# A change to a kernel

A Trainium2 kernel in raw Bass. Each change is traced through the code before it is run; then its result is given, and at the end why.

## The inputs

From the reference program:

~~~python
D_MODEL = 1024
BATCH = 1
SEQ = 2048
DEPTH = 2
GRID_W = 64
CTX_LEN = 256
HEAD_DIM = 64
N_Q_HEADS = 12
N_KV_HEADS = 4
Q_PER_KV = N_Q_HEADS // N_KV_HEADS
ATTN_W = N_Q_HEADS * HEAD_DIM
KV_W = N_KV_HEADS * HEAD_DIM
ROPE_THETA = 10000.0
ROPE_PAIRS = HEAD_DIM // 4
Q_BLOCK = 128
N_FGROUPS = 4
FGROUP_W = 64
FNET_W = N_FGROUPS * FGROUP_W
EVEN_MIX_W = ATTN_W + FNET_W
EVEN_IN_W = 2 * ATTN_W + 2 * KV_W + 2 * FNET_W
EVEN_SPLITS = [ATTN_W, 2 * ATTN_W, 2 * ATTN_W + KV_W, 2 * ATTN_W + 2 * KV_W, 2 * ATTN_W + 2 * KV_W + FNET_W]
MLSTM_HEADS = 4
MLSTM_HEAD_DIM = 256
MLSTM_W = MLSTM_HEADS * MLSTM_HEAD_DIM
CHUNK = 128
N_GATES = 4 * MLSTM_HEADS
ODD_IN_W = 5 * MLSTM_W + N_GATES
ODD_SPLITS = [MLSTM_W, 2 * MLSTM_W, 3 * MLSTM_W, 4 * MLSTM_W, 5 * MLSTM_W]
N_EVEN = (DEPTH + 1) // 2
N_ODD = DEPTH // 2
ALPHA = (2.0 * DEPTH) ** 0.25
BETA = (8.0 * DEPTH) ** -0.25
EPS = 1e-6
kernel_name = 'hybrid_gqa_fnet_mlstm_prefix_dit'
_drawn_inputs = setup_inputs
def setup_inputs(seed: int = 0) -> dict:
    key = jax.random.key(seed)
    ks = jax.random.split(key, 17)
    nrm = lambda k, shape, std: jax.random.normal(k, shape, jnp.float32) * std
    lin = jnp.linspace(3.0, 6.0, MLSTM_HEADS, dtype=jnp.float32)
    zer = jnp.zeros((MLSTM_HEADS,), jnp.float32)
    gate_base = jnp.concatenate([zer, lin, zer, lin])
    return {
        'x': nrm(ks[0], (BATCH, SEQ, D_MODEL), 1.0),
        'c': nrm(ks[1], (BATCH, D_MODEL), 1.0),
        'ctx': nrm(ks[2], (BATCH, CTX_LEN, D_MODEL), 1.0),
        'c_ctx': nrm(ks[3], (D_MODEL,), 1.0),
        'ada_w': nrm(ks[4], (DEPTH, D_MODEL, 3 * D_MODEL), 0.5 * D_MODEL ** -0.5),
        'ada_b': nrm(ks[5], (DEPTH, 3 * D_MODEL), 0.02),
        'post_ln_gain': 1.0 + nrm(ks[6], (DEPTH, D_MODEL), 0.02),
        'post_ln_bias': nrm(ks[7], (DEPTH, D_MODEL), 0.02),
        'even_w_in': nrm(ks[8], (N_EVEN, D_MODEL, EVEN_IN_W), D_MODEL ** -0.5),
        'even_q_gain': 1.0 + nrm(ks[9], (N_EVEN, HEAD_DIM), 0.02),
        'even_k_gain': 1.0 + nrm(ks[10], (N_EVEN, HEAD_DIM), 0.02),
        'even_f_gain': 1.0 + nrm(ks[11], (N_EVEN, N_FGROUPS, FGROUP_W), 0.02),
        'even_w_fmix': nrm(ks[12], (N_EVEN, N_FGROUPS, FGROUP_W, FGROUP_W), FGROUP_W ** -0.5),
        'even_w_out': nrm(ks[13], (N_EVEN, EVEN_MIX_W, D_MODEL), BETA * EVEN_MIX_W ** -0.5),
        'odd_w_in': nrm(ks[14], (N_ODD, D_MODEL, ODD_IN_W), D_MODEL ** -0.5),
        'odd_gate_bias': gate_base + nrm(ks[15], (N_ODD, N_GATES), 0.1),
        'odd_w_out': nrm(ks[16], (N_ODD, MLSTM_W, D_MODEL), BETA * MLSTM_W ** -0.5),
    }
def setup_inputs(seed=0):
    import zlib
    import numpy as np
    out = dict(_drawn_inputs(seed))
    spreads = {}
    factors = {'even_q_gain': 8.0, 'even_k_gain': 8.0, 'even_f_gain': 21.807}
    for name, (base, spread) in spreads.items():
        noise = np.random.default_rng([zlib.crc32(name.encode()), seed]).standard_normal(out[name].shape)
        drawn = base * np.exp(spread * noise) if base else spread * noise
        out[name] = __import__('jax').numpy.asarray(drawn.astype(out[name].dtype))
    for name, factor in factors.items():
        out[name] = (out[name] * factor).astype(out[name].dtype)
    return out
~~~

## The kernel

This version passes the check below. Parts that the changes do not touch are left out, as marked.

~~~python
from contextlib import ExitStack
import numpy as np
import concourse.bass as bass
from concourse import mybir
F32 = mybir.dt.float32
F32R = mybir.dt.float32r
ALU = mybir.AluOpType
ACT = mybir.ActivationFunctionType
AX = mybir.AxisListType
P = 128
D = 1024
KD = D // P
# ... lines 13 to 15 left out
CT = CTX // P
# ... lines 17 to 20 left out
QPK = NQ // NKV
# ... lines 22 to 34 left out
class Memory:
# ... lines 36 to 39 left out
    def ps(self, name, shape=(P, 512)):
        return self.stack.enter_context(self.nc.psum_tensor(name, list(shape), F32))
    def sem(self, name, count=None):
        new = [self.nc.alloc_semaphore(name if count is None else f"{name}{i}") for i in range(count or 1)]
        self.sems += new
        return new[0] if count is None else new
# ... lines 46 to 56 left out
class Steps:
    def __init__(self, eng, sem, base=0):
        self.eng, self.sem, self.base, self.n = eng, sem, base, 0
# ... lines 60 to 62 left out
    def wait(self):
        self.eng.wait_ge(self.sem, self.base + self.n)
def modulation(nc, m, a, s, keep):
# ... lines 66 to 92 left out
    with nc.Block() as block:
# ... lines 94 to 105 left out
        def _(act):
            act.wait_ge(small, 64)
            nc.scalar.activation(sil[:], ct[:], ACT.Silu).then_inc(silu_done, 1)
            for n, (l, src, h) in enumerate(rows):
# ... lines 110 to 159 left out
def normalised(nc, m, layer, x_src, mod, h_hi, h_lo, first, count, ident):
# ... lines 161 to 174 left out
    hi_done, lo_done, ready = m.sem(tag + "hi", 2), m.sem(tag + "lo", 2), m.sem(tag + "ready")
    with nc.Block() as block:
# ... lines 177 to 183 left out
        def _(dve):
# ... lines 185 to 197 left out
            def modulate(n, p, v):
                dve.wait_ge(mcol_done, n + 1)
                dve.wait_ge(tr_done[p], v + 1)
                dve.wait_ge(lo_done[p], v)
# ... lines 202 to 217 left out
        def _(pool):
# ... lines 219 to 226 left out
            def low_part(n, p, v):
                pool.wait_ge(hi_done[p], v + 1)
                nc.gpsimd.tensor_tensor(h_lo[:, :, n, :], hf[:, p], h_hi[:, :, n, :].bitcast(F32), ALU.subtract).then_inc(lo_done[p], 1)
# ... lines 230 to 238 left out
        def _(act):
            act.wait_ge(ready, 1)
            nc.scalar.activation(warm[:], half[:], ACT.Identity).then_inc(warm_done, 1)
            with act.Fori(0, count // 2) as v:
                for p in range(2):
                    act.wait_ge(mcol_done, 2 * v + p + 1)
                    act.wait_ge(tr_done[p], v + 1)
                    act.wait_ge(lo_done[p], v)
                    for k in range(KD // 2, KD):
                        ins = nc.scalar.activation(hf[:, p, k, :], tp[p][:, k // 4, (k % 4) * P:(k % 4 + 1) * P],
                                                   ACT.Identity, bias=mcol[:, p, 0, k:k + 1], scale=mcol[:, p, 1, k:k + 1])
# ... lines 250 to 267 left out
def projected(nc, m, tag, w_src, out, h_hi, h_lo, wbuf, chunks, first, tiles, gates=None):
# ... lines 269 to 273 left out
    w_ld, hi_done, lo_done = m.sem(tag + "w_ld"), m.sem(tag + "w_hi"), m.sem(tag + "w_lo")
# ... lines 275 to 277 left out
    if gates is not None:
# ... lines 279 to 281 left out
        spans = [(t0, min(4, nt - t0)) for t0 in range(0, nt, 4)]
# ... lines 283 to 288 left out
    with nc.Block() as block:
# ... lines 290 to 300 left out
        def _(act):
# ... lines 302 to 304 left out
            def load(c, v, p):
                act.wait_ge(lo_done, c)
# ... lines 307 to 312 left out
        def _(pool):
            def split(c, v, p):
                pool.wait_ge(w_ld, 16 * c + 16)
                pool.wait_ge(hi_done, c + 1)
                nc.gpsimd.tensor_tensor(wlo[:, p], wst[:], whi[:, p].bitcast(F32), ALU.subtract).then_inc(lo_done, 1)
            over_chunks(pool, split)
        @block.vector
        def _(dve):
            if gates is not None:
# ... lines 322 to 325 left out
                for i, (t0, n) in enumerate(spans):
                    dve.wait_ge(g_mm, i + 1)
                    nc.vector.tensor_scalar(graw[:, (first + t0) * P:(first + t0 + n) * P], gacc[i % 2][:, 0:n * P], gbias[:], None, ALU.add).then_inc(g_out, 1)
# ... lines 329 to 339 left out
        def _(pe):
            if gates is not None:
                pe.wait_ge(g_split, 2)
                for i, (t0, n) in enumerate(spans):
                    if i >= 2:
                        pe.wait_ge(g_out, i - 1)
                    for k in range(KD):
                        mm = split_mm(nc, gacc[i % 2][:, 0:n * P], wg_hi[:, k, :], wg_lo[:, k, :],
                                      h_hi[:, k, t0:t0 + n, :].rearrange("p t n -> p (t n)"), h_lo[:, k, t0:t0 + n, :].rearrange("p t n -> p (t n)"),
                                      k == 0, k == KD - 1)
                    mm.then_inc(g_mm, 1)
            def products(c, v, p):
                pe.wait_ge(lo_done, c + 1)
# ... lines 353 to 359 left out
def projections(nc, m, a, s, keep, layer, graw):
    ncols = (W0_COLS, W1_COLS)[layer]
    x_src, w_src, out = ((a["x"], a["w0"], s["proj0"]), (s["x1"], a["w1"], s["proj1"]))[layer]
    for part, (first, count) in enumerate(PARTS):
# ... lines 364 to 386 left out
def wait(eng, sem, base, n):
    if not (isinstance(n, int) and n <= 0):
        eng.wait_ge(sem, base + n)
def heads(nc, m, a, s, keep, kres, vres):
# ... lines 391 to 411 left out
    hi_done, lo_done = m.sem("hd_hi_done"), m.sem("hd_lo_done")
# ... lines 413 to 415 left out
    with nc.Block() as block:
# ... lines 417 to 464 left out
                    nc.gpsimd.tensor_tensor(rs[:], ss[:], eps[:], ALU.add).then_inc(ready, 1)
                    pool.wait_ge(ready, n + 3)
                    nc.gpsimd.tensor_tensor(rs[:], rs[:], half[:], ALU.pow).then_inc(rs_done, 1)
                    pool.wait_ge(nrm_done, n + 1)
                    pool.wait_ge(rot_done, n)
                    for i in range(2):
                        nc.gpsimd.tensor_tensor(prod[:, 2 + i], nrm[:, :, 32:64], rope[:, p, 1 - i, :].unsqueeze(1).broadcast_to([P, NHD, 32]), ALU.mult).then_inc(prod_done, 1)
        @block.vector
        def _(dve):
            dve.wait_ge(const, 32)
            nc.vector.tensor_scalar(gq[:], gq[:], float(HD) ** 0.5, None, ALU.mult).then_inc(const, 1)
            nc.vector.tensor_scalar(gf[:], gf[:], float(HD) ** 0.5, None, ALU.mult).then_inc(const, 1)
            dve.wait_ge(const, 34)
            with dve.Fori(0, NT // 2) as v:
                for p in range(2):
                    n = 2 * v + p
                    K = 5
                    c = Steps(dve, chain, n * K)
                    dve.wait_ge(sq_done, n + 1)
                    nc.vector.tensor_reduce(ss[:], sq[:].rearrange("p (h d) -> p h d", d=HD), AX.X, ALU.add).then_inc(ss_done, 1)
                    dve.wait_ge(rs_done, n + 1)
                    dve.wait_ge(prod_done, 2 * n)
                    c.did(nc.vector.tensor_tensor(nrm[:], raw[:, p, 0:bq].rearrange("p (h d) -> p h d", d=HD), rs[:, 0:NHD].unsqueeze(2).broadcast_to([P, NHD, HD]), ALU.mult))
                    c.wait()
                    nc.vector.tensor_tensor(nrm[:], nrm[:], gq[:].rearrange("p (h d) -> p h d", d=HD), ALU.mult).then_inc(nrm_done, 1)
                    dve.wait_ge(un_stored[p], 16 * v)
                    c.did(nc.vector.tensor_tensor(un[:, p].rearrange("p (h d) -> p h d", d=HD), raw[:, p, C_U:C_GATE].rearrange("p (h d) -> p h d", d=HD),
                                                  rs[:, C_U // HD:].unsqueeze(2).broadcast_to([P, FW // HD, HD]), ALU.mult))
                    dve.wait_ge(nrm_done, n + 1)
                    for i in range(2):
                        c.did(nc.vector.tensor_tensor(prod[:, i], nrm[:, :, 0:32], rope[:, p, i, :].unsqueeze(1).broadcast_to([P, NHD, 32]), ALU.mult))
                    c.wait()
                    nc.vector.tensor_tensor(un[:, p], un[:, p], gf[:], ALU.mult).then_inc(un_done, 1)
                    dve.wait_ge(prod_done, 2 * n + 2)
                    c.did(nc.vector.tensor_tensor(rot[:, p, :, 0:32], prod[:, 0], prod[:, 2], ALU.subtract))
                    nc.vector.tensor_tensor(rot[:, p, :, 32:64], prod[:, 1], prod[:, 3], ALU.add).then_inc(rot_done, 1)
                    assert c.n == K
                    dve.wait_ge(hi_done, 3 * n + 1)
                    nc.vector.tensor_tensor(vres[:, n, :, HD:P], raw[:, p, C_V:C_U].rearrange("p (h d) -> p h d", d=HD), vres[:, n, :, 0:HD].bitcast(F32), ALU.subtract).then_inc(raw_used[p], 1)
                    dve.wait_ge(hi_done, 3 * n + 3)
                    dve.wait_ge(rot_done, n + 1)
                    nc.vector.tensor_tensor(parts[:, 0:NQ, HD:P], rot[:, p, 0:NQ, :], parts[:, 0:NQ, 0:HD].bitcast(F32), ALU.subtract).then_inc(lo_done, 1)
                    for i in range(2):
                        nc.vector.tensor_tensor(parts[:, NHD:, i * HD:(i + 1) * HD], rot[:, p, NQ:NHD, :], parts[:, NQ:NHD, 0:HD].bitcast(F32), ALU.subtract).then_inc(lo_done, 1)
                    for g in (1, 3):
                        dve.wait_ge(tr_done[g], n + 1)
                        src = tp[g][:].rearrange("p (h n) -> p h n", n=P)
                        dst = qt[:, p, 4 * g:4 * g + 4, :] if g < 3 else kres[:, 4 * (g - 3):4 * (g - 3) + 4, bass.ds(n * P, P)]
                        nc.vector.tensor_copy(dst, src).then_inc(tr_out[g], 1)
        @block.tensor
        def _(pe):
            with pe.Fori(0, NT // 2) as v:
                for p in range(2):
                    n = 2 * v + p
                    pe.wait_ge(lo_done, 3 * n + 3)
                    for g in range(NGR):
                        pe.wait_ge(tr_out[g], n)
                        for i in range(4):
                            tr = nc.tensor.transpose(tp[g][:, i * P:(i + 1) * P], parts[:, 4 * g + i, :].bitcast(F32), ident[:])
                        tr.then_inc(tr_done[g], 1)
def attention(nc, m, a, s, keep, kres, vres, tag, q0, nq, nk):
    groups = [(4 * b, min(4, nk - 4 * b)) for b in range((nk + 3) // 4)]
    G, M = len(groups), QPK * nq
    V = M // 2
    q = m.sb(tag + "q", [P, 2, P], F32R)
    e = m.sb(tag + "e", [P, 2, nk * P])
    e_hi = m.sb(tag + "e_hi", [P, nk, 2, P], F32R)
    e_lo = m.sb(tag + "e_lo", [P, nk, 2, P], F32R)
    vcur = m.sb(tag + "vcur", [P, nk, P], F32R)
    mx = m.sb(tag + "mx", [P, G + 1])
    nbias = m.sb(tag + "nbias", [P, 2])
    esum = m.sb(tag + "esum", [P, 2, G])
    tot = m.sb(tag + "tot", [P, 2])
    rden = m.sb(tag + "rden", [P, 2])
    ot = m.sb(tag + "ot", [P, 2, P])
    o = m.sb(tag + "o", [P, 2, HD])
    fold = m.sb(tag + "fold", [P, P])
    sc = [m.ps(tag + f"sc{b}") for b in range(G)]
    tp = [m.ps(tag + f"tp{i}") for i in range(2)]
    acc = m.ps(tag + "acc")
# ... lines 545 to 556 stand in the diff
            before(g)
            for p in range(2):
                body(g, p, p, 0)
            if V > 2:
                with eng.Fori(1, V - 1) as v:
                    for p in range(2):
                        body(g, 2 * v + p, p, v)
            for p in range(2):
                body(g, M - 2 + p, p, V - 1)
            after(g)
    none = lambda g: None
    fixed = lambda i: isinstance(i, int)
    is_last = lambda i: fixed(i) and i == M - 1
    in_first = lambda i: fixed(i) and i < 2
    with nc.Block() as block:
        @block.sync
        def _(sp):
            sp.dma_start(fold[:], a["fold"]).then_inc(fold_ld, 16)
            def load(g, i, p):
                sp.dma_start(q[:, p, :].bitcast(F32), s["q"][QPK * g + i // nq, i % nq + q0]).then_inc(q_ld[p], 16)
            def store(g, i, p):
                sp.wait_ge(o_done, g * M + i + 1)
                sp.dma_start(s["attn"][bass.ds((i % nq + q0) * P, P), bass.ds((QPK * g + i // nq) * HD, HD)], o[:, p, :]).then_inc(stored[p], 16)
            def before(g):
                for p in range(2):
                    load(g, p, p)
            def body(g, i, p, v):
                if not (fixed(i) and i >= M - 2):
                    sp.wait_ge(s_done, (g * M + i + 1) * G)
                    load(g, i + 2, p)
                if p == 1 and not in_first(i):
                    for k in range(2):
                        store(g, i - 3 + k, k)
            def after(g):
                for k in range(2):
                    store(g, M - 2 + k, k)
            over_heads(sp, before, body, after)
            for p in range(2):
                sp.wait_ge(stored[p], 16 * V * NKV)
        @block.scalar
        def _(act):
            def hi(g, i, p, v, b):
                t0, w = groups[b]
                act.wait_ge(t_done, (g * M + i) * G + b + 1)
                wait(act, pv_done, (g * V + v - 1) * G, b + 1 if not in_first(i) else 0)
                nc.scalar.activation(e_hi[:, t0:t0 + w, p, :], tp[(p * G + b) % 2][:, 0:w * P].rearrange("p (t n) -> p t n", n=P), ACT.Copy).then_inc(hi_done, 1)
            def out(g, v):
                act.wait_ge(pv_done, (g * V + v + 1) * G)
# ... lines 605 to 621 stand in the diff
            dve.wait_ge(fold_ld, 16)
            def maximum(g, i, b):
                dve.wait_ge(s_done, (g * M + i) * G + b + 1)
                nc.vector.reduce_max(mx[:, b:b + 1], sc[b][:, 0:groups[b][1] * P], AX.X).then_inc(mx_done, 1)
            def bias(g, i, p):
                n = (g * M + i) * (G + 1)
                dve.wait_ge(mx_done, n + G)
                nc.vector.reduce_max(mx[:, G:G + 1], mx[:, 0:G], AX.X).then_inc(mx_done, 1)
                dve.wait_ge(mx_done, n + G + 1)
                nc.vector.tensor_scalar(nbias[:, p:p + 1], mx[:, G:G + 1], -scale, None, ALU.mult).then_inc(bias_done, 1)
            def lo(g, i, p, b):
# ... lines 633 to 647 stand in the diff
            def before(g):
                nc.vector.tensor_copy(vcur[:], vres[:, 0:nk, g, :].bitcast(F32)).then_inc(v_done, 1)
                for b in range(G):
# ... lines 651 to 665 stand in the diff
            pe.wait_ge(fold_ld, 16)
            def scores(g, i, p, v, b):
                t0, w = groups[b]
                if b == 0:
                    pe.wait_ge(q_ld[p], 16 * (g * V + v + 1))
                wait(pe, e_done, (g * M + i - 1) * G, b + 1 if not (fixed(i) and i == 0) else 0)
                for k in range(2):
                    mm = nc.tensor.matmul(sc[b][:, 0:w * P], q[:, p, :], kres[:, g + NKV * k, t0 * P:(t0 + w) * P], start=(k == 0), stop=(k == 1))
                mm.then_inc(s_done, 1)
# ... lines 675 to 681 stand in the diff
            def values(g, v, b):
                t0, w = groups[b]
                pe.wait_ge(lo_done, (g * M + 2 * v + 1) * G + b + 1)
                if b == 0:
                    pe.wait_ge(v_done, g + 1)
                    pe.wait_ge(o_done, g * M + 2 * v)
                for t in range(t0, t0 + w):
                    nc.tensor.matmul(acc[:, 0:2 * P], vcur[:, t, :], e_hi[:, t].rearrange("p a n -> p (a n)"), start=(t == 0), stop=False)
                    mm = nc.tensor.matmul(acc[:, 0:2 * P], vcur[:, t, :], e_lo[:, t].rearrange("p a n -> p (a n)"), start=False, stop=(t == nk - 1))
                mm.then_inc(pv_done, 1)
            def folded(g, v):
                pe.wait_ge(ot_done, g * V + v + 1)
                for p in range(2):
                    mm = nc.tensor.matmul(acc[:, (2 + p) * P:(3 + p) * P], ot[:, p, :], fold[:], start=True, stop=True)
                mm.then_inc(fold_done, 1)
            def before(g):
# ... lines 698 to 715 stand in the diff
def fourier(nc, m, a, s, keep):
    jobs = ((0, CT, "dft_ctx"), (CT, LT, "dft_lat"))
    H = LT // 2
    u = m.sb("fo_u", [P, NT, FW])
    ev, od = m.sb("fo_ev", [P, H - 1, FW]), m.sb("fo_od", [P, H - 1, FW])
    z = m.sb("fo_z", [P, H + 1 + 2, 3, FW])
    tabs = [m.sb("fo_" + name, [P, 2, R, P]) for _, R, name in jobs]
    head_tab, mix = m.sb("fo_head", [P, 2, P]), m.sb("fo_mix", [P, 2, P])
    g12 = m.sb("fo_g", [P, 2, 2, P])
    yt = m.sb("fo_yt", [P, 2, 4, P])
    o = m.sb("fo_o", [P, 2, FW])
    pg, py, po = m.ps("fo_pg"), [m.ps(f"fo_py{i}") for i in range(2)], [m.ps(f"fo_po{i}") for i in range(2)]
    ld, chain, z_done = m.sem("fo_ld"), m.sem("fo_chain"), m.sem("fo_z_done")
    g_mm, g_done = m.sem("fo_g_mm"), m.sem("fo_g_done")
    y_mm, y_out, o_mm, o_out, stored = m.sem("fo_y_mm"), m.sem("fo_y_out"), m.sem("fo_o_mm"), m.sem("fo_o_out"), m.sem("fo_stored", 2)
    outs = [(j, R, r, (H + 1 + r if j == 0 else min(r, R - r)), j == 1 and r > H) for j, (_, R, _) in enumerate(jobs) for r in range(R)]
    with nc.Block() as block:
        @block.sync
        def _(sp):
            sp.dma_start(head_tab[:], a["dft_head"].rearrange("c p n -> p c n")).then_inc(ld, 16)
            sp.dma_start(mix[:], a["fmix"].rearrange("c p n -> p c n")).then_inc(ld, 16)
            sp.dma_start(u[:], s["un"].rearrange("(t p) n -> p t n", p=P)).then_inc(ld, 16)
            for tab, (_, _, name) in zip(tabs, jobs):
                sp.dma_start(tab[:], a[name]).then_inc(ld, 16)
            for n, (j, R, r, _, _) in enumerate(outs):
                sp.wait_ge(o_out, n + 1)
                rows = s["four"][0:CTX] if j == 0 else s["four"][CTX:T]
                sp.dma_start(rows.rearrange("(m r) c -> r m c", r=R)[r], o[:, n % 2, :]).then_inc(stored[n % 2], 16)
            for i in range(2):
                sp.wait_ge(stored[i], 16 * (len(outs) // 2))
        @block.vector
        def _(dve):
            dve.wait_ge(ld, 80)
            c = Steps(dve, chain)
            c.did(nc.vector.tensor_tensor(z[:, H + 1, 0, :], u[:, 0], u[:, 1], ALU.add))
            c.did(nc.vector.tensor_tensor(z[:, H + 2, 0, :], u[:, 0], u[:, 1], ALU.subtract))
            x = u[:, CT:]
            c.did(nc.vector.tensor_tensor(ev[:], x[:, 1:H], x[:, LT - 1:H:-1], ALU.add))
            c.did(nc.vector.tensor_tensor(od[:], x[:, 1:H], x[:, LT - 1:H:-1], ALU.subtract))
            for r in range(H + 1):
                c.did(nc.vector.tensor_tensor(z[:, r, 0, :], x[:, 0], x[:, H], ALU.add if r % 2 == 0 else ALU.subtract))
            c.did(nc.vector.memset(z[:, 0:H + 1:H, 1:3, :], 0.0))
            for i in range(1, H):
                c.wait()
                for r in range(H + 1):
                    co = float(np.cos(2 * np.pi * ((i * r) % LT) / LT))
                    c.did(nc.vector.scalar_tensor_tensor(z[:, r, 0, :], ev[:, i - 1], co, z[:, r, 0, :], ALU.mult, ALU.add))
                for r in range(1, H):
                    si = -float(np.sin(2 * np.pi * ((i * r) % LT) / LT))
                    if i == 1:
                        c.did(nc.vector.tensor_scalar(z[:, r, 1, :], od[:, 0], si, None, ALU.mult))
                    else:
                        c.did(nc.vector.scalar_tensor_tensor(z[:, r, 1, :], od[:, i - 1], si, z[:, r, 1, :], ALU.mult, ALU.add))
            c.wait()
            nc.vector.tensor_scalar(z[:, 1:H, 2, :], z[:, 1:H, 1, :], -1.0, None, ALU.mult).then_inc(z_done, 1)
            for n in range(len(outs)):
                dve.wait_ge(o_mm, n + 1)
                if n >= 2:
                    dve.wait_ge(stored[n % 2], 16 * (n // 2))
                nc.vector.tensor_copy(o[:, n % 2, :], po[n % 2][:, 0:FW]).then_inc(o_out, 1)
        @block.scalar
        def _(act):
            act.wait_ge(g_mm, 1)
            nc.scalar.activation(g12[:], pg[:].rearrange("p (c h n) -> p c h n", c=2, h=2), ACT.Copy).then_inc(g_done, 1)
            for n in range(len(outs)):
                act.wait_ge(y_mm, n + 1)
                if n >= 2:
                    act.wait_ge(o_mm, n - 1)
                nc.scalar.activation(yt[:, n % 2], py[n % 2][:].rearrange("p (c n) -> p c n", c=4), ACT.Copy).then_inc(y_out, 1)
        @block.tensor
        def _(pe):
            pe.wait_ge(ld, 80)
            for c in range(2):
                for h in range(2):
                    mm = nc.tensor.matmul(pg[:, (2 * c + h) * P:(2 * c + h + 1) * P], head_tab[:, c, :], mix[:, h, :], start=True, stop=True)
            mm.then_inc(g_mm, 1)
            pe.wait_ge(z_done, 1)
            def mixed(n):
                pe.wait_ge(y_out, n + 1)
                if n == 0:
# ... lines 796 to 802 left out
            for n, (j, R, r, slot, conj) in enumerate(outs):
# ... lines 804 to 806 left out
                re, im, nim = (z[:, slot, i, :] for i in range(3))
                if conj:
                    im, nim = nim, im
                for h in range(2):
                    cols = slice(h * P, (h + 1) * P)
                    for c, terms in enumerate((((re, co), (im, si)), ((re, si), (nim, co)))):
# ... lines 813 to 815 left out
                        for i, (lhs, rhs) in enumerate(terms):
# ... lines 817 to 821 left out
def mixer_out(nc, m, a, s, keep, layer, out):
    L0 = layer == 0
    tag = f"mo{layer}_"
    t0 = 0 if L0 else CT
    N = NT - t0
# ... lines 827 to 845 left out
    sg_done, tr_done, hi_done, lo_done = m.sem(tag + "sg_done"), m.sem(tag + "tr"), m.sem(tag + "hi"), m.sem(tag + "lo")
# ... lines 847 to 850 left out
    def over_turns(eng, before, body, after=None):
# ... lines 852 to 861 left out
    def tile(fn, n, p, v, step):
        q = (p + step) % 2
        w = v + (p + step - q) // 2
        if not isinstance(n, int) or 0 <= n + step < N:
            fn(n + step, q, w)
    first = lambda n: isinstance(n, int) and n == 0
    with nc.Block() as block:
        @block.sync
        def _(sp):
# ... lines 871 to 874 left out
            def inputs(n, p, v):
                sp.wait_ge(y_done[p], v)
                rows = bass.ds((n + t0) * P, P)
# ... lines 878 to 885 left out
            def residual(n, p, v):
                sp.wait_ge(x_used[p], v)
                sp.dma_start(x[:, p, :], x_src[bass.ds((n + t0) * P, P), :]).then_inc(x_ld[p], 16)
# ... lines 889 to 900 left out
        def _(act):
            act.wait_ge(const, 16 * (4 if L0 else 3))
            fn = ACT.Silu if L0 else ACT.Sigmoid
            def gates(n, p, v):
# ... lines 905 to 907 left out
                nc.scalar.activation(sg[:], ins[:, p, NIN // 2:NIN, :], fn).then_inc(sg_done, 1)
# ... lines 909 to 953 left out
        def _(dve):
# ... lines 955 to 961 left out
            def post(n, p, v):
# ... lines 963 to 973 left out
                c.wait()
# ... lines 975 to 978 left out
                c.wait()
# ... lines 980 to 995 left out
            def low_part(n, p, v):
                dve.wait_ge(hi_done, n + 1)
                nc.vector.tensor_tensor(y_lo[:, p], tp[p][:].rearrange("p a (k n) -> p (a k) n", n=P), y_hi[:, p].bitcast(F32), ALU.subtract).then_inc(lo_done, 1)
# ... lines 999 to 1008 left out
        def _(pe):
            def products(n, p):
                if first(n):
                    pe.wait_ge(w_lo, 2)
                pe.wait_ge(lo_done, n + 1)
# ... lines 1014 to 1019 left out
            def turned(n, p, v):
                pe.wait_ge(y_done[p], v + 1)
                if not (isinstance(n, int) and n < 2):
                    pe.wait_ge(lo_done, n - 1)
                for k in range(KD):
                    tr = nc.tensor.transpose(tp[p][:, k // 4, (k % 4) * P:(k % 4 + 1) * P], y[:, p, k * P:(k + 1) * P], keep["ident"][:])
                tr.then_inc(tr_done, 1)
            def body(n, p, v):
                tile(turned, n, p, v, 1)
                products(n, p)
            over_turns(pe, lambda: turned(0, 0, 0), body)
    m.end()
def gate_rows(nc, m, a, keep, graw, mrow, cols, dec):
    R = NR
# ... lines 1034 to 1037 left out
    tot, amax, tot_t, amax_t, m_t, m_in_t, m_in, m_last = (small(n) for n in ("tot", "amax", "tot_t", "amax_t", "m_t", "m_in_t", "m_in", "m_last"))
# ... lines 1039 to 1046 left out
    blocks = [(i, t0, min(4, NT - t0)) for i in range(2) for t0 in range(0, NT, 4)]
    ch = lambda ap: ap.rearrange("p (c n) -> p c n", n=P)
    bc = lambda ap: ap.unsqueeze(2).broadcast_to([R, NT, P])
    with nc.Block() as block:
# ... lines 1051 to 1058 left out
        def _(act):
            nc.scalar.activation(tmp[:], graw[64:64 + R, :], ACT.Abs).then_inc(s_done, 1)
            act.wait_ge(s_done, 1)
            nc.scalar.activation(tmp[:], tmp[:], ACT.Exp, scale=-1.0).then_inc(s_done, 1)
            act.wait_ge(s_done, 2)
            nc.scalar.activation(tmp[:], tmp[:], ACT.Ln, bias=1.0).then_inc(s_done, 1)
            for n, (dst, sc) in enumerate(((arrs[0][64:64 + R, :], 1.0), (arrs[1][0:R, :], 1.0), (arrs[1][64:64 + R, :], -1.0), (decr[0:R, :], 1.0))):
                act.wait_ge(diff_done, n + 1)
                nc.scalar.activation(dst, dst, ACT.Exp, scale=sc).then_inc(s_done, 1)
        @block.vector
        def _(dve):
            c = Steps(dve, v_done)
            def do(ins):
                c.did(ins)
                c.wait()
# ... lines 1074 to 1088 left out
            for dst, src in ((tot, cum), (amax, cmax)):
                do(V.tensor_copy(dst[FW_, :], src[FW_, P - 1::P]))
                do(V.tensor_copy(dst[BW_, :], src[BW_, 0::P]))
            for dst, src in ((tot_t, tot), (amax_t, amax)):
# ... lines 1093 to 1111 left out
            for n, (i, t0, w) in enumerate(blocks):
                dve.wait_ge(tr_done, n + 1)
                src = tp[n % 2][:, 0:w * P].rearrange("p (t g r) -> p t g r", g=4, r=32)
                for t in range(w):
                    V.tensor_copy(cols[:, t0 + t, i], src[:, t, :, 0:MH]).then_inc(tr_out, 1)
# ... lines 1117 to 1119 left out
        def _(pe):
            out_n = 0
            for n, (i, t0, w) in enumerate(blocks):
                if n == 0:
                    pe.wait_ge(scaled, 1)
                if i == 1 and t0 == 0:
# ... lines 1126 to 1128 left out
                for t in range(w):
                    tr = nc.tensor.transpose(tp[n % 2][:, t * P:(t + 1) * P], arrs[i][:, (t0 + t) * P:(t0 + t + 1) * P], keep["ident"][:])
# ... lines 1131 to 1136 left out
def mlstm(nc, m, a, s, keep, mrow, cols, dec):
    VC = MD + 2
# ... lines 1139 to 1147 left out
    inter, total = m.sb("ml_inter", [P, 2, VC]), m.sb("ml_total", [P, 2, VC])
# ... lines 1149 to 1156 left out
    col_done, tr_done, tr_out, sc_mm, mx_mm = (m.sem("ml_" + x) for x in ("col", "tr", "tr_out", "sc", "mx"))
    dw_done, sw_done, in_mm, st_mm, up_mm, vw_done = (m.sem("ml_" + x) for x in ("dw", "sw", "in", "st", "up", "vw"))
    inter_done, total_done, den_done, h_done, up_half, up_done = (m.sem("ml_" + x) for x in ("inter", "total", "den", "h", "up_half", "up_done"))
# ... lines 1160 to 1165 left out
    with nc.Block() as block:
# ... lines 1167 to 1186 left out
        def _(pool):
            nc.gpsimd.memset(vb[:, :, :, :, MD:MD + 1], 1.0).then_inc(ready, 1)
            nc.gpsimd.memset(vb[:, :, :, :, MD + 1:VC], 0.0).then_inc(ready, 1)
            def weighted(u, base, ldv, cv):
# ... lines 1191 to 1193 left out
                wait(pool, up_mm, base, u - 1)
# ... lines 1195 to 1211 left out
        def _(act):
            with act.Fori(0, TURNS) as v:
# ... lines 1214 to 1218 left out
                def decays(u):
# ... lines 1220 to 1223 left out
                    nc.scalar.activation(dw[:, u % 2, :], pmx[:, 0:P], ACT.Exp, bias=ccol[:, p, d, 0, d, hh:hh + 1], scale=-1.0).then_inc(dw_done, 1)
                def from_state(u):
# ... lines 1226 to 1228 left out
                    nc.scalar.activation(inter[:, u % 2, :], pst[:, 0:VC], ACT.Copy, scale=ccol[:, p, d, 1, d, hh:hh + 1]).then_inc(inter_done, 1)
# ... lines 1230 to 1238 left out
        def _(dve):
# ... lines 1240 to 1245 left out
            def update(u, base, cv):
# ... lines 1247 to 1250 left out
                for k, sem in enumerate((up_half, up_done)):
# ... lines 1252 to 1257 left out
            with dve.Fori(0, TURNS) as v:
# ... lines 1259 to 1267 left out
                def outputs(u):
# ... lines 1269 to 1272 left out
                    V.tensor_tensor(total[:, u % 2, :], pin[:, 0:VC], inter[:, u % 2, :], ALU.add).then_inc(total_done, 1)
                    dve.wait_ge(total_done, b + u + 1)
                    c = Steps(dve, den_done, 3 * (b + u))
                    x = total[:, u % 2, MD:MD + 1]
                    c.did(V.scalar_tensor_tensor(den[:, 0:1], x, -1.0, x, ALU.mult, ALU.max))
                    c.wait()
                    c.did(V.tensor_tensor(den[:, 1:2], den[:, 0:1], ccol[:, p, d, 1, 2 + d, hh:hh + 1], ALU.max))
                    c.wait()
                    c.did(V.reciprocal(den[:, 2:3], den[:, 1:2]))
                    c.wait()
                    if hh == 0:
                        dve.wait_ge(stored[d][p], 16 * v)
                    V.tensor_scalar(h[:, d, p, hh * MD:(hh + 1) * MD], total[:, u % 2, 0:MD], den[:, 2:3], None, ALU.mult).then_inc(h_done, 1)
# ... lines 1286 to 1293 left out
        def _(pe):
# ... lines 1295 to 1305 left out
            with pe.Fori(0, TURNS) as v:
                b = NU * v
                def turned(u):
                    p, d, hh = U[u]
                    pe.wait_ge(ld[d][p], 48 * v + 80)
                    pe.wait_ge(tr_out, b + max(u - 1, 0))
                    for k, src in enumerate((qb, qb, kb, kb)):
                        x = nc.tensor.transpose(tp[u % 2][:, k * P:(k + 1) * P], src[:, d, p, hh * MD + (k % 2) * P:hh * MD + (k % 2 + 1) * P], keep["ident"][:])
                    x.then_inc(tr_done, 1)
# ... lines 1315 to 1334 left out
                turned(0)
                for u in range(NU):
                    if u + 1 < NU:
                        turned(u + 1)
# ... lines 1339 to 1373 left out
def tables():
    t = {"ident": np.eye(P)}
    t["fold"] = np.concatenate([np.concatenate([np.eye(HD)] * 2), np.zeros((P, P - HD))], 1)
# ... lines 1377 to 1385 left out
        R = length // P
# ... lines 1387 to 1400 left out
def program(nc, a, out):
    m = Memory(nc)
    dram = lambda name, shape: nc.dram_tensor(name, list(shape), F32, kind="Internal").ap()
# ... lines 1404 to 1461 left out
~~~

## The check

Each version is built for the chip and then run in the instruction-level simulator with its race detector on. The run must end, and the outputs must be finite and agree with the reference within bounds. A version can fail by a data race, a semaphore race, a deadlock, NaN or inf, wrong values, a read of memory that it has not written, or a refusal by the build. The simulator fills memory that was never written with NaN and refuses most reads of bytes that still belong to an earlier tile.

## Change 1, to the kernel above

~~~diff
--- before.py
+++ after.py
@@ -545,12 +545,21 @@
     fold_ld, v_done = m.sem(tag + "fold_ld"), m.sem(tag + "v")
     q_ld, s_done, mx_done, bias_done = m.sem(tag + "q_ld", 2), m.sem(tag + "s"), m.sem(tag + "mx"), m.sem(tag + "bias")
     e_done, t_done, hi_done, lo_done = m.sem(tag + "e"), m.sem(tag + "t"), m.sem(tag + "hi"), m.sem(tag + "lo")
-    pv_done, r_done, ot_done, fold_done = m.sem(tag + "pv"), m.sem(tag + "r"), m.sem(tag + "ot"), m.sem(tag + "fold")
+    pv_done, ot_done, fold_done = m.sem(tag + "pv"), m.sem(tag + "ot"), m.sem(tag + "fold")
+    tot_done, rden_done = m.sem(tag + "tot"), m.sem(tag + "rden")
     o_done, stored = m.sem(tag + "o"), m.sem(tag + "stored", 2)
     scale = HD ** -0.5
-    own = {b + 2: b for b in range(G - 2)}
-    later = {i: b for i, b in enumerate(range(max(G - 2, 0), G))}
-    OUT_AT, FOLD_AT, NORM_AT = min(2, G - 1), min(3, G - 1), G - 1
+    T_LAG, H_LAG, L_LAG = (1, 2, 2) if G > 2 else (0, 0, 0)
+    if G > 2:
+        OWN, BEFORE = {(1, G - 1): [0], (1, G): [1]}, {(0, 0): [2], (0, 2): [3], (0, G): list(range(4, G))}
+        OUT_AT, FOLD_AT, NORM_AT = (1, 0), (1, 1), (1, 2)
+    else:
+        OWN, BEFORE = {(1, G): list(range(G))}, {}
+        OUT_AT = FOLD_AT = NORM_AT = (0, 0)
+    def lagging(fn, lag, slot):
+        for b in range(G):
+            if min(b + lag, G) == slot:
+                fn(b)
     def over_heads(eng, before, body, after):
         with eng.Fori(0, NKV) as g:
             eng.wait_ge(o_done, g * M)
@@ -605,17 +614,17 @@
                 nc.scalar.activation(ot[:], acc[:, 0:2 * P].rearrange("p (t n) -> p t n", n=P), ACT.Copy).then_inc(ot_done, 1)
             def body(g, i, p, v):
                 act.wait_ge(bias_done, g * M + i + 1)
-                for b, (t0, w) in enumerate(groups):
-                    wait(act, t_done, (g * M + i - 2) * G, b + 1 if not in_first(i) else 0)
-                    if b == 0 and not in_first(i):
-                        act.wait_ge(r_done, 2 * (g * M + i - 1))
-                    nc.scalar.activation(e[:, p, t0 * P:(t0 + w) * P], sc[b][:, 0:w * P], ACT.Exp, bias=nbias[:, p:p + 1], scale=scale,
-                                         accum_out=esum[:, p, b:b + 1]).then_inc(e_done, 1)
-                    if b:
-                        hi(g, i, p, v, b - 1)
-                    if p == 0 and b == OUT_AT and not in_first(i):
+                for b in range(G + 1):
+                    if b < G:
+                        t0, w = groups[b]
+                        wait(act, t_done, (g * M + i - 2) * G, b + 1 if not in_first(i) else 0)
+                        if b == 0 and not in_first(i):
+                            act.wait_ge(tot_done, g * M + i - 1)
+                        nc.scalar.activation(e[:, p, t0 * P:(t0 + w) * P], sc[b][:, 0:w * P], ACT.Exp, bias=nbias[:, p:p + 1], scale=scale,
+                                             accum_out=esum[:, p, b:b + 1]).then_inc(e_done, 1)
+                    lagging(lambda k: hi(g, i, p, v, k), H_LAG, b)
+                    if (p, b) == OUT_AT and not in_first(i):
                         out(g, v - 1)
-                hi(g, i, p, v, G - 1)
             over_heads(act, none, body, lambda g: out(g, V - 1))
         @block.vector
         def _(dve):
@@ -633,15 +642,17 @@
                 t0, w = groups[b]
                 dve.wait_ge(hi_done, (g * M + i) * G + b + 1)
                 nc.vector.tensor_tensor(e_lo[:, t0:t0 + w, p, :], tp[(p * G + b) % 2][:, 0:w * P].rearrange("p (t n) -> p t n", n=P), e_hi[:, t0:t0 + w, p, :].bitcast(F32), ALU.subtract).then_inc(lo_done, 1)
-            def denominator(g, i, p):
-                n = 2 * (g * M + i)
+            def total(g, i, p):
                 dve.wait_ge(e_done, (g * M + i + 1) * G)
-                nc.vector.reduce_sum(tot[:, p:p + 1], esum[:, p, :], AX.X).then_inc(r_done, 1)
-                dve.wait_ge(r_done, n + 1)
-                nc.vector.reciprocal(rden[:, p:p + 1], tot[:, p:p + 1]).then_inc(r_done, 1)
+                if p == 0 and not in_first(i):
+                    dve.wait_ge(rden_done, g * V + i // 2)
+                nc.vector.reduce_sum(tot[:, p:p + 1], esum[:, p, :], AX.X).then_inc(tot_done, 1)
+            def reciprocals(g, v):
+                dve.wait_ge(tot_done, g * M + 2 * v + 2)
+                nc.vector.reciprocal(rden[:], tot[:]).then_inc(rden_done, 1)
             def norm(g, v):
                 dve.wait_ge(fold_done, g * V + v + 1)
-                dve.wait_ge(r_done, 2 * (g * M + 2 * v + 2))
+                dve.wait_ge(rden_done, g * V + v + 1)
                 for p in range(2):
                     dve.wait_ge(stored[p], 16 * (g * V + v))
                     nc.vector.tensor_scalar(o[:, p, :], acc[:, (2 + p) * P:(2 + p) * P + HD], rden[:, p:p + 1], None, ALU.mult).then_inc(o_done, 1)
@@ -651,15 +662,17 @@
                     maximum(g, 0, b)
                 bias(g, 0, 0)
             def body(g, i, p, v):
-                for b in range(G):
-                    if not is_last(i):
+                for b in range(G + 1):
+                    if b < G and not is_last(i):
                         maximum(g, i + 1, b)
                         if b == G - 1:
                             bias(g, i + 1, 1 - p)
-                    lo(g, i, p, b)
-                    if p == 0 and b == NORM_AT and not in_first(i):
+                    lagging(lambda k: lo(g, i, p, k), L_LAG, b)
+                    if (p, b) == NORM_AT and not in_first(i):
                         norm(g, v - 1)
-                denominator(g, i, p)
+                total(g, i, p)
+                if p == 1:
+                    reciprocals(g, v)
             over_heads(dve, before, body, lambda g: norm(g, V - 1))
         @block.tensor
         def _(pe):
@@ -675,7 +688,7 @@
             def turned(g, i, p, b):
                 t0, w = groups[b]
                 pe.wait_ge(e_done, (g * M + i) * G + b + 1)
-                wait(pe, lo_done, (g * M + i) * G - 1, b if not (fixed(i) and i * G + b < 2) else 0)
+                wait(pe, lo_done, (g * M + i) * G - 2, b + 1 if not (fixed(i) and i * G + b < 2) else 0)
                 for t in range(w):
                     mm = nc.tensor.transpose(tp[(p * G + b) % 2][:, t * P:(t + 1) * P], e[:, p, (t0 + t) * P:(t0 + t + 1) * P], keep["ident"][:])
                 mm.then_inc(t_done, 1)
@@ -698,18 +711,19 @@
                 for b in range(G):
                     scores(g, 0, 0, 0, b)
             def body(g, i, p, v):
-                for b in range(G):
-                    if not is_last(i):
+                for b in range(G + 1):
+                    if b < G and not is_last(i):
                         scores(g, i + 1, 1 - p, v + p, b)
-                    if p == 1 and b in own:
-                        values(g, v, own[b])
-                    if p == 0 and b in later and not in_first(i):
-                        values(g, v - 1, later[b])
-                    turned(g, i, p, b)
-                    if p == 0 and b == FOLD_AT and not in_first(i):
-                        folded(g, v - 1)
+                    lagging(lambda k: turned(g, i, p, k), T_LAG, b)
+                    for k in OWN.get((p, b), ()):
+                        values(g, v, k)
+                    if not in_first(i):
+                        for k in BEFORE.get((p, b), ()):
+                            values(g, v - 1, k)
+                        if (p, b) == FOLD_AT:
+                            folded(g, v - 1)
             def after(g):
-                for b in later.values():
+                for b in (k for ks in BEFORE.values() for k in ks):
                     values(g, V - 1, b)
                 folded(g, V - 1)
             over_heads(pe, before, body, after)
~~~

### Trace

1. Hunks in order.
- Semaphores and constants: `r_done` goes, `tot_done` and `rden_done` arrive. `T_LAG`, `H_LAG`, `L_LAG`, `OWN`, `BEFORE`, the `*_AT` pairs and `lagging` place work in slots 0..G.
- Scalar body: exponentials, `hi` and `out` move; they touch `e`, `esum`, `sc`, `tp`, `acc`.
- Vector: `denominator` splits into `total` and `reciprocals` (`tot`, `rden`); `lo` and `norm` move.
- Tensor `turned`: the `lo_done` wait is rewritten. Body and `after`: the positions of `turned`, `values` and `folded`.

2. Sizes. SEQ and CTX_LEN give 2304 tokens, so 18 key tiles. `groups` then has G = 5 (4,4,4,4,2), and sc, tp and acc fill 5+2+1 = 8 banks. With nq = 16, M = 48 and V = 24. The context call is taken as nk = 2, nq = 2: G = 1, M = 6, V = 3; the call lines are left out.

3. Slots at G = 5. Lag 1 puts `turned` 0..4 in slots 1..5. Lag 2 puts `hi` and `lo` 0,1,2 in slots 2,3,4 and both 3 and 4 in slot 5, because min(6,5) = 5. Each group appears once. At G = 1 all lags are 0 and each lands in slot 0.

4. Does `turned` still protect `tp`? The bank is `(p * G + b) % 2`, which follows flat index i*G+b because a pair has an even count. The new wait is `(g*M+i)*G - 2 + b + 1`. At i=1, b=0 it is gMG+4, so flat 3 has been read by `lo`, and flat 5 reuses that bank. At i=0, b=2 it is gMG+1, flat 0. The former form passed n = 0 at b = 0, and `if not (isinstance(n, int) and n <= 0)` skipped that wait; the new form does not. With G = 1, i = 2 waits for gM+1, which is `lo` of i=0. The skipped first two are covered across heads by `eng.wait_ge(o_done, g * M)`. `lo` itself waits for `hi_done`, so both readers are finished.

5. Is the order of `values` still 0..4, as counted `pv_done` waits assume? In body p=1 come group 0 at slot 4 and group 1 at slot 5. In the next p=0 body come 2 at slot 0, 3 at slot 2, 4 at slot 5. The last pair gets 2,3,4 from `after`. So pv_done reaches (gV+v)G+b+1 exactly when group b of pair v is finished. `hi` waits `(g * V + v - 1) * G` plus b+1 before overwriting `e_hi`, and `lo` follows `hi_done` before writing `e_lo`. Both overwrites are ordered.

6. Bank `acc`. `values(v,0)` waits `o_done >= g*M + 2v`, meaning both norms of pair v-1 have read the folded columns. `out(v-1)` waits for pv_done (gV+v)G, `folded` waits for `ot_done`, `norm` for `fold_done`. `folded(v-1)` sits at (1,1), before `values(v,0)` at (1,4), hence outside any open accumulation. The Trainium skill says a `first_mm` matmul clears written bits over the bank, not data; with the first group complete, nothing accumulates onto it afterwards. ACT, DVE and PE therefore take turns on this bank.

7. Could a cycle arise in the middle pair? Taking i = 2v:
- PE slot 0: `scores(i+1,0)` needs exp(i,0); `values(v-1,2)` needs lo(i-1,2), slot 4 of the earlier vector body.
- ACT slot 2: hi0 needs turned(i,0), PE slot 1. DVE slot 2: max(i+1,2) needs PE slot 2, then lo0.
- PE slot 3: turned(i,2) needs lo0, which depends only on scores up to slot 2.
- ACT slot 4: exp4 follows hi1, which needs turned(i,1) in PE slot 2; hi2 needs turned(i,2), and `values(v-1,2)` was in slot 0.
- PE slot 5: turned(i,4) needs lo2, in DVE slot 4 after scores slot 4. Then values(v-1,4).
- ACT slot 5: hi3 needs values(v-1,3) at PE slot 2; hi4 needs values(v-1,4) at PE slot 5, which itself needs only the previous row's lo4. No loop.

8. i = 2v+1. ACT does exp0, then `out(v-1)`, satisfied by PE (0,5). PE (1,1): turned 0 needs lo(2v,3), in DVE's earlier slot 5; `folded` needs `out`. DVE (1,2): max(2v+2,2), lo0, then `norm(v-1)`. PE slot 2 follows `folded`, so that maximum is reachable. `values(v,0)` at PE slot 4 needs lo0 and this norm, both in DVE slot 2. turned(.,3) there needs lo1, DVE slot 3, served by PE slot 3. All edges point backward.

9. First and last trips. At i = 0,1 `not in_first` drops `BEFORE`, `FOLD_AT`, `OUT_AT` and `NORM_AT`; `OWN` still issues values 0 and 1 of pair 0. At i = 47 scores and maxima are dropped, and `turned` needs only `lo`. Then PE values 2,3,4, fold; ACT out; DVE norm.

10. G = 1. PE p=0: scores, turned, folded(v-1); p=1: scores, turned, and values(v,0) in slot 1. ACT p=0: exp, hi, out(v-1), the latter on values(v-1,0) already issued. DVE p=0: max, bias, lo, norm(v-1), needing the fold that PE issues after turned. `values(v,0)` then finds o_done at gM+2v. The loop in `after` is empty, correctly, since OWN did group 0.

11. Denominators. `total(i)` makes tot_done gM+i+1. exp(i,0) waits for gM+i-1, so `esum[:, p]` of i-2 has been summed. `reciprocals(v)` waits for gM+2v+2, both columns, and makes rden_done gV+v+1, which `norm(v)` awaits. Does a new `total` overwrite `tot` too soon? `dve.wait_ge(rden_done, g * V + i // 2)` at p=0 is gV+v, the preceding reciprocal, and p=1 follows it. For a new head the o_done wait implies it.

12. `rden` overwrite: is norm(v-1) still reading? It sits at (1,2), earlier on the same in-order DVE queue than `reciprocals(v)` at the end of that body. The Trainium skill describes the VectorE queue as strict FIFO, with the next op normally starting after the pipe drains; its stale-data warning concerns a read after a write, which here waits on `rden_done`. `reciprocals(v)` also waits for `tot_done` gM+2v+2, which `total` of row 2v+1 makes after norm(v-1), so the read precedes the write.

13. `e` reuse: exp(i,b) waits for turned(i-2,b) through t_done. `sc[b]` reuse waits for e_done, and e_done follows `bias_done`, hence the maximum's read. Sync: load i+2 waits for all scores of i; store of pair v-1 waits on o_done from DVE (1,2), and the loads PE needs up to then (2v+2, 2v+3) were issued earlier. `norm` waits stored 16(gV+v-1), issued one pair before.

14. Legality and names. `reciprocal` on [P,2] SBUF is an ordinary Vector instruction. Semaphore names `tot` repeat a tensor name, as `e` and `o` already do in passing code; one semaphore is added per call. The largest count, 4*48*5 = 960, is unchanged in kind.

15. Weighing: no fault followed from the steps. The riskiest access is `turned` rewriting `tp` while `lo` lags two slots; the `lo_done` wait at `- 2, b + 1` closes it. The `pv_done` order also holds. The forecast is a pass, with residual doubt about the same-engine reuse of `rden`.

Verdict before the run: it passes the check (chance of passing: 89 in 100).

### Result

The version passed the check.

## Why change 1 passed

A near version failed with a data race:

~~~text
PsumBankConflict: PSUM bank conflict (core 0): PE WRITE(al_tp1) and the earlier DVE READ(al_tp1) both use PSUM bank 6, partitions 0-31, and nothing orders them: the earlier instruction is DVE instruction #723 and engine PE is only synchronized with DVE instructions through #722.
Prior Instruction I-5050 : DVE TensorTensor wait:S[al_hi]>=R[DVE_tmp_4991] out=[dt.float32r@al_e_lo_set+3072:[[4608, 128], [256, 4], [1, 128]]] in=[dt.float32@al_tp1_set:[[512, 128], [1, 512]], dt.float32@al_e_hi_set+3072:[[4608, 128], [256, 4], [1, 128]]] op=AluOpType.subtract  update:S[al_lo]++1
[cut]
~~~

From that version to this one:

~~~diff
--- before.py
+++ after.py
@@ -689,5 +689,5 @@
                 t0, w = groups[b]
                 pe.wait_ge(e_done, (g * M + i) * G + b + 1)
-                wait(pe, lo_done, (g * M + i) * G - 1, b if not (fixed(i) and i * G + b < 2) else 0)
+                wait(pe, lo_done, (g * M + i) * G - 2, b + 1 if not (fixed(i) and i * G + b < 2) else 0)
                 for t in range(w):
                     mm = nc.tensor.transpose(tp[(p * G + b) % 2][:, t * P:(t + 1) * P], e[:, p, (t0 + t) * P:(t0 + t + 1) * P], keep["ident"][:])
~~~

The weakest place is `turned` at b = 0, which rewrites the PSUM bank read by group 3 of the previous row.

The helper skips a wait when `isinstance(n, int) and n <= 0`. The near version's `(g * M + i) * G - 1, b` adds up to the same value as `- 2, b + 1`, but it passes n = 0 at b = 0 and emits no wait. The new form passes 1.

The message fits. Offset 3072 in `e_lo` is 12 × 256, so the read is `lo` of group 3 in an even row, from `tp1`. The next write of `tp1` is, likely, `turned(i + 1, b = 0)`: index 5 for i = 0. PE knew DVE only through #722, likely `lo` of group 2, which group 4's `turned` had awaited.

The old kernel skipped this wait too. For every row, `bias` of the next row came after `lo` of group 3 on the in-order DVE queue, and `exp`, which `turned` awaits, waits for `bias_done`. Before `turned` of an even row, `values(g, v - 1, later[b])` with group 3 also awaited that `lo` of the odd row before it. The lags put that `lo` after `bias`, and `BEFORE` puts that `values` after `turned`.

The rule, from the message and the PSUM page: two engines on one bank and quadrant must be ordered.

On a chip. No chip run of this version is shown, and a pass in the simulator leaves that open.

The trace in hindsight. The forecast was right. Step 4 decided it: it noted that the former form skipped n = 0 at b = 0 and that flat 5 waits for flat 3; it did not say that the lags made the wait necessary.

Step 7, "depends only on scores up to slot 2": `lo` of group 0 also needs `turned(i,0)` and `pv_done` of the preceding pair, through `hi`. Step 9, "`turned` needs only `lo`": it also waits for `e_done`. Step 14, "The largest count, 4*48*5 = 960": with the same sizes `mx_done` reaches 4*48*6 = 1152, and each `q_ld` and `stored` semaphore reaches 16*24*4 = 1536; the change leaves these counts as they were. None of the three changes the outcome.

The context sizes in step 2 are a guess, since the calls are left out; 18 key tiles agree with the message's 4608 = 18 × 256. The pass settles, for the simulator, the residual doubt about `rden` reuse.

To carry over. When work on a shared PSUM bank is delayed by some slots, check each reuse for an explicit wait at its first index, including a helper that drops a wait on zero, because order formerly given by neighbouring instructions may be gone.
